# A change to a kernel

A Trainium2 kernel in Tile. Each change is traced through the code before it is run; then its result is given, and at the end why.

## The inputs

From the reference program:

~~~python
D_MODEL = 2048
BATCH = 1
SEQ = 256
DEPTH = 1
CTX_LEN = 256
GRID_W = 64
EPS = 1e-6
MLA_HEADS = 8
MLA_Q_RANK = 512
MLA_KV_RANK = 256
MLA_NOPE = 128
MLA_ROPE = 64
MLA_V = 128
MLA_SCALE = (MLA_NOPE + MLA_ROPE) ** -0.5
ROPE_BASE = 10000.0
Q_BLOCK = 128
DN_HEADS = 8
DN_DK = 128
DN_DV = 128
DN_QKV = DN_HEADS * (2 * DN_DK + DN_DV)
CONV_W = 5
CHUNK = 64
PEER_HEADS = 8
PEER_KEYS = 128
PEER_EXPERTS = PEER_KEYS * PEER_KEYS
PEER_QDIM = 256
PEER_TOPK = 16
PEER_BLOCK = 64
IN_SIZES = (MLA_Q_RANK, MLA_KV_RANK, MLA_ROPE, DN_QKV, DN_HEADS * DN_DV,
            DN_HEADS, DN_HEADS, DN_HEADS, DN_HEADS, D_MODEL, D_MODEL)
D_IN = sum(IN_SIZES)
IN_POINTS = tuple(int(p) for p in np.cumsum(IN_SIZES)[:-1])
kernel_name = 'hybrid_mla_gdn_peer_block'
_drawn_inputs = setup_inputs
def setup_inputs(seed: int = 0) -> dict:
    key = jax.random.key(seed)
    ks = jax.random.split(key, 26)
    f32 = jnp.float32
    L, D = DEPTH, D_MODEL
    def nrm(k, shape, scale=1.0):
        return jax.random.normal(k, shape, f32) * scale
    dt = jnp.exp(jax.random.uniform(ks[14], (L, 2, DN_HEADS), f32, math.log(1e-3), math.log(1e-1)))
    return {
        'x': nrm(ks[0], (BATCH, SEQ, D)),
        'c': nrm(ks[1], (BATCH, D)),
        'ctx': nrm(ks[2], (BATCH, CTX_LEN, D)),
        'c_ctx': nrm(ks[3], (D,)),
        'w_mod': nrm(ks[4], (L, D, 6 * D), 0.5 * D ** -0.5),
        'b_mod': nrm(ks[5], (L, 6 * D), 0.02),
        'norm1_w': 1.0 + nrm(ks[6], (L, D), 0.1),
        'w_in': nrm(ks[7], (L, D, D_IN), D ** -0.5),
        'mla_q_norm_w': 1.0 + nrm(ks[8], (L, MLA_Q_RANK), 0.1),
        'mla_kv_norm_w': 1.0 + nrm(ks[9], (L, MLA_KV_RANK), 0.1),
        'w_uq': nrm(ks[10], (L, MLA_Q_RANK, MLA_HEADS * (MLA_NOPE + MLA_ROPE)), MLA_Q_RANK ** -0.5),
        'w_ukv': nrm(ks[11], (L, MLA_KV_RANK, MLA_HEADS * (MLA_NOPE + MLA_V)), MLA_KV_RANK ** -0.5),
        'dn_conv_w': nrm(ks[12], (L, CONV_W, DN_QKV), CONV_W ** -0.5),
        'dn_a_log': jnp.log(jax.random.uniform(ks[13], (L, 2, DN_HEADS), f32, 1.0, 16.0)),
        'dn_dt_bias': dt + jnp.log(-jnp.expm1(-dt)),
        'dn_norm_w': 1.0 + nrm(ks[15], (L, DN_DV), 0.1),
        'w_branch_a': nrm(ks[16], (L, MLA_HEADS * MLA_V, D), (MLA_HEADS * MLA_V) ** -0.5),
        'w_branch_b': nrm(ks[17], (L, DN_HEADS * DN_DV, D), (DN_HEADS * DN_DV) ** -0.5),
        'w_out': nrm(ks[18], (L, D, D), D ** -0.5),
        'norm2_w': 1.0 + nrm(ks[19], (L, D), 0.1),
        'peer_w_q': nrm(ks[20], (L, D, PEER_HEADS * PEER_QDIM), D ** -0.5),
        'peer_sub_keys': nrm(ks[21], (L, 2, PEER_KEYS, PEER_QDIM // 2), (PEER_QDIM // 2) ** -0.5),
        'peer_u': nrm(ks[22], (L, PEER_EXPERTS, D), D ** -0.5),
        'peer_v': nrm(ks[23], (L, PEER_EXPERTS, D), PEER_HEADS ** -0.5),
        'final_norm_w': 1.0 + nrm(ks[24], (D,), 0.1),
    }
def setup_inputs(seed=0):
    import zlib
    import numpy as np
    out = dict(_drawn_inputs(seed))
    spreads = {}
    factors = {'ctx': 2.772,
     'b_mod': 3.751,
     'norm1_w': 2.863,
     'mla_q_norm_w': 8.0,
     'mla_kv_norm_w': 8.0,
     'w_uq': 3.422,
     'dn_a_log': 2.753,
     'dn_norm_w': 4.518,
     'norm2_w': 6.794,
     'peer_u': 2.672}
    for name, (base, spread) in spreads.items():
        noise = np.random.default_rng([zlib.crc32(name.encode()), seed]).standard_normal(out[name].shape)
        drawn = base * np.exp(spread * noise) if base else spread * noise
        out[name] = __import__('jax').numpy.asarray(drawn.astype(out[name].dtype))
    for name, factor in factors.items():
        out[name] = (out[name] * factor).astype(out[name].dtype)
    return out
~~~

## The kernel

This version passes the check below. Parts that the changes do not touch are left out, as marked.

~~~python
from contextlib import ExitStack
import numpy as np
import concourse.bass as bass
import concourse.tile as tile
from concourse import mybir
from concourse._compat import with_exitstack
F32 = mybir.dt.float32
F32R = mybir.dt.float32r
BF16 = mybir.dt.bfloat16
F16 = mybir.dt.float16
U32 = mybir.dt.uint32
AF = mybir.ActivationFunctionType
OP = mybir.AluOpType
AX = mybir.AxisListType
D = 2048
KB = 16
T = 256
TT = 512
NH = 8
EPS = 1e-6
MLA_SCALE = 192.0 ** -0.5
DK_SCALE = 128.0 ** -0.5
NEG = -1.0e30
WS = 2.0 ** 15
CHUNKS = tuple((k, k + 2) for k in range(0, 16, 2))
C_BMOD, C_N1, C_N2, C_QN, C_KVN, C_CONV, C_DNW, C_ALOG, C_DTB = 0, 96, 112, 128, 132, 134, 254, 255, 256
N_COL = 257
K_ID, K_IOTA, K_I16, K_PERSIST = 0, 128, 256, 272
A_PERM, A_DUPI, A_DUPP, A_COS, A_SIN, A_UF, A_UB, A_SEL = 0, 128, 256, 384, 640, 896, 1024, 1152
A_RM, N_CA = 1168, 1168 + 2 * 128
def shape_constants():
# ... lines 32 to 38 left out
    for m in range(128):
        base, d = m // 32 * 32, m % 32
        if d < 16:
            perm[base + d + 16, m] = -1.0
        else:
            perm[base + d - 16, m] = 1.0
    ca[:, A_PERM:A_PERM + 128] = perm
# ... lines 46 to 53 left out
    for p in range(128):
        d = p % 64
        a = (ang_r if d < 32 else ang_c)[:, d % 16]
        ca[p, A_COS:A_COS + T] = np.cos(a)
        ca[p, A_SIN:A_SIN + T] = np.sin(a)
# ... lines 59 to 63 left out
    for d in range(2):
        low = i[None, :] < i[:, None] if d == 0 else i[None, :] > i[:, None]
        ca[:, A_RM + d * 128:A_RM + (d + 1) * 128] = np.where(low, np.float32(NEG), np.float32(0.0))
    return ck, ca
# ... lines 68 to 83 left out
WIN = win_order()
WIN_AT = {k: i for i, k in enumerate(WIN)}
def col_tiles(w, cols):
    k = w.shape[0] // 128
    c = np.concatenate(cols)
    g = np.take(w, np.maximum(c, 0), axis=1)
    if (c < 0).any():
        g[:, c < 0] = 0
    return np.ascontiguousarray(g.reshape(k, 128, len(cols), 128).transpose(2, 1, 0, 3))
def layout(x, c, ctx, c_ctx, w_mod, b_mod, norm1_w, w_in, mla_q_norm_w, mla_kv_norm_w, w_uq, w_ukv, dn_conv_w,
# ... lines 94 to 101 left out
    a["cc"] = cc
    a["crow"] = np.ascontiguousarray(c[0].reshape(1, D))
    wm = w_mod[0]
    w1 = wm[:, :2 * D].reshape(KB, 128, 2, D)
    for q, (k0, k1) in enumerate(CHUNKS):
        n = (k1 - k0) * 128
        g = 512 // n
        a["wmod1_%d" % q] = np.ascontiguousarray(
            w1[..., k0 * 128:k1 * 128].reshape(KB // g, g, 128, 2 * n).transpose(0, 2, 1, 3)).reshape(KB // g, 128, 1024)
    a["wmod2"] = np.ascontiguousarray(wm[:, 2 * D:].T.reshape(64, 128, D))
    cols = np.zeros((128, N_COL), np.float32)
    cols[:, C_BMOD:C_BMOD + 96] = b_mod[0].reshape(96, 128).T
# ... lines 114 to 147 left out
def tile_block(ctx: ExitStack, tc: tile.TileContext, I, out, dbg=None, upto=99):
    nc = tc.nc
    act, dve, pool, pe, sp = nc.scalar, nc.vector, nc.gpsimd, nc.tensor, nc.sync
    L, R = "left", "right"
    dbg = dbg or (lambda name, ap: None)
    def open_pool(name, bufs=1, side=None, space=None):
        st = ExitStack()
        kw = {}
        if side is not None:
            kw["side"] = side
        if space is not None:
            kw["space"] = space
        ctx.callback(st.close)
        return st.enter_context(tc.tile_pool(name=name, bufs=bufs, **kw)), st
    act.preload_act_table_set("natural_log_exp_and_others")
    kp, _ = open_pool("kp", side=L)
    st = {"extra": None}
    st["pool"], st["stack"] = open_pool("stream", side=L)
    dram, _ = open_pool("dram", space=bass.MemoryType.DRAM)
    ps_open = []
    def psum_pool(name):
        if ps_open:
            ps_open.pop()[1].close()
        ps_open.append(open_pool(name, space=bass.MemoryType.PSUM))
    def bank(tag, bufs):
        return ps_open[0][0].tile([128, 512], F32, name="ps_" + tag, tag=tag, bufs=bufs)
    def mm_ps():
        return bank("mm", 2)
    def d_ps():
        return bank("d", 3)
    def r_ps():
        return bank("r", 2)
    def o_ps():
        return bank("o", 1)
    def load_raw(src, n=1024):
        raw = st["pool"].tile([128, 1024], F32, name="raw", bufs=4)
        dst = raw[:, :n]
        if len(src.shape) == 3:
            dst = dst.rearrange("p (a b) -> p a b", a=src.shape[1])
        sp.dma_start(dst, src)
        return raw[:, :n]
    cnt = {"lo": 0}
    def split(raw):
        ne = st["ne"] if st["extra"] is not None else 0
        p, n = (st["extra"], ne) if cnt["lo"] % (4 + ne) >= 4 else (st["pool"], 4)
        hi = p.tile([128, 512], F32R, name="hi", bufs=n)
        lo = p.tile([128, 512], F32R, name="lo", bufs=n)
        act.copy(hi, raw)
        cnt["lo"] += 1
        dve.tensor_tensor(lo, raw, hi.bitcast(F32), op=OP.subtract)
        return hi, lo
    def unit(src):
        raw = load_raw(src)
        return [split(raw[:, i:i + 512]) for i in range(0, raw.shape[-1], 512)]
    def mm3(o, lhs, rhs, start, stop, shared=False):
        lh, ll = lhs
        rh, rl = rhs
        pe.matmul(o, lh, rh, start=start, stop=False, skip_group_check=shared)
        pe.matmul(o, lh, rl, start=False, stop=False, skip_group_check=shared)
        pe.matmul(o, ll, rh, start=False, stop=stop, skip_group_check=shared)
    def blk(u, i):
        hi, lo = u[i // 4]
        i %= 4
        return hi[:, i * 128:(i + 1) * 128], lo[:, i * 128:(i + 1) * 128]
    ident = kp.tile([128, 128], F32, name="ck")
    sp.dma_start(ident, I["ck"][:, K_ID:K_ID + 128])
    cols = kp.tile([128, N_COL], F32, name="cols")
    sp.dma_start(cols, I["cols"])
    ones = kp.tile([128, 128], F32, name="ones")
    dve.memset(ones, 1.0)
    epsc = kp.tile([128, 1], F32, name="epsc")
    dve.memset(epsc, EPS)
    modc = kp.tile([128, 96], F32, name="modc")
    modx = kp.tile([128, 32], F32, name="modx")
    x1_d = dram.tile([2, 128, D], F32, name="x1_d")
    gate_d = dram.tile([32, 128, T], F32, name="gate_d")
    kr_d = dram.tile([128, TT], F32, name="kr_d")
    a_d = dram.tile([NH, 8, 128, 32], F32, name="a_d")
    q_d = dram.tile([NH, 8, 128, 32], F32, name="q_d")
    yb_d = dram.tile([128, NH, T], F32, name="yb_d")
    cq_d = dram.tile([128, 4, T], F32, name="cq_d")
    crow_d = dram.tile([2, 1024], F32, name="crow_d")
    ckv_d = dram.tile([128, 2, TT], F32, name="ckv_d")
    def rstd_of(o, ss, n, tmp, newton):
        act.activation(o, ss, AF.Ln, bias=epsc, scale=1.0 / n)
        act.activation(o, o, AF.Exp, scale=-0.5)
        if newton:
            dve.tensor_scalar(tmp, ss, -0.5 / n, -0.5 * EPS, op0=OP.mult, op1=OP.add)
            dve.tensor_tensor(tmp, tmp, o, op=OP.mult)
            dve.tensor_tensor(tmp, tmp, o, op=OP.mult)
            dve.scalar_tensor_tensor(o, tmp, 1.5, o, op0=OP.add, op1=OP.mult)
    def sigmoid_of(o, x):
        act.activation(o, x, AF.Abs)
        act.activation(o, o, AF.Exp, scale=-1.0)
        act.activation(o, o, AF.Ln, bias=1.0)
        dve.scalar_tensor_tensor(o, x, 0.0, o, op0=OP.min, op1=OP.subtract)
        act.activation(o, o, AF.Exp)
    hp, st_h = open_pool("hp", side=R)
    h_hi = hp.tile([128, KB, TT], F32R, name="h_hi")
    h_lo = hp.tile([128, KB, TT], F32R, name="h_lo")
    p0, st_0 = open_pool("p0", side=L)
    cc = p0.tile([128, KB, 32], F32, name="cc")
    sp.dma_start(cc, I["cc"])
    sc_ = p0.tile([128, KB, 32], F32, name="sc_")
    sigmoid_of(sc_, cc)
    dve.tensor_tensor(sc_, sc_, cc, op=OP.mult)
    xT = p0.tile([128, KB, TT], F32, name="xT")
    psum_pool("ps1")
    selp = p0.tile([128, 2], F32, name="selp")
    for g in range(4):
        dve.tensor_copy(selp[32 * g:32 * g + 32, :], ident[32 * g:32 * g + 32, 32 * g:32 * g + 2])
    first = [load_raw(I["wmod1_0"][i]) for i in range(4)]
    for k in range(0, KB, 4):
        sp.dma_start(xT[:, k:k + 4], I["xT"][:, k:k + 4])
    ssp = o_ps()
    for k in range(KB):
        sq = p0.tile([128, TT], F32, name="sq", bufs=3)
# ... lines 265 to 269 left out
    rst = p0.tile([128, TT], F32, name="rst")
    tmp0 = p0.tile([128, TT], F32, name="hf", bufs=2)
    rstd_of(rst, ssp, D, tmp0, True)
    EARLY = (("misc",), (("k", 0),), (("v", 0),), (("ckv", 0),), (("ckv", 1),), (("k", 1),))
    early = {}
    wsc = p0.tile([128, 2, KB], F32, name="wsc")
    def x_part(q):
        for k in range(*CHUNKS[q]):
            dve.tensor_tensor(xT[:, k], xT[:, k], rst, op=OP.mult)
    def mod_mm(q, o):
        n = (CHUNKS[q][1] - CHUNKS[q][0]) * 128
        g = 512 // n
        for k in range(KB):
            if k % g == 0:
                raw = first.pop(0) if first else load_raw(I["wmod1_%d" % q][k // g])
            for i in range(2):
                m = (2 * k + (i ^ (k // 2 & 1))) % 4
                at = (k % g) * 2 * n + i * n
                pe.matmul(o[32 * m:32 * m + 32, i * n:i * n + n], sc_[:, k, :], raw[:, at:at + n],
                          start=k < 2, stop=k >= KB - 2, skip_group_check=True)
            if k % g == g - 1:
                yield
    def early_load(q):
# ... lines 293 to 295 left out
        for key in sum(EARLY, ()):
            raw = p0.tile([128, 256], F32, name="wraw", bufs=12)
            sp.dma_start(raw[:, :n], I["win"][WIN_AT[key], :, k0 * 128:k1 * 128])
            hi = p0.tile([128, 256], F32R, name="whi", bufs=12)
            lo = p0.tile([128, 256], F32R, name="wlo", bufs=12)
            act.copy(hi[:, :n], raw[:, :n])
            dve.tensor_tensor(lo[:, :n], raw[:, :n], hi[:, :n].bitcast(F32), op=OP.subtract)
            wq_.append((hi, lo))
        return wq_
    def h_part(q, o):
        k0, k1 = CHUNKS[q]
        nk = k1 - k0
        sb = p0.tile([128, 512], F32, name="msb", bufs=2)
        act.copy(sb, o)
        modp = o
        for j in range(2 * nk):
            pe.matmul(modp[:, 2 * j:2 * j + 2], sb[:, j * 128:(j + 1) * 128], selp, start=True, stop=True)
        mv = modp[:, :4 * nk].rearrange("p (b r) -> p b r", r=2)
        for i in (1, 0):
            a, z = 16 * i + k0, 16 * i + k1
            dve.tensor_tensor(modc[:, a:z], mv[:, i * nk:(i + 1) * nk, 0], cols[:, C_BMOD + a:C_BMOD + z], op=OP.add)
            dve.tensor_tensor(modx[:, a:z], mv[:, i * nk:(i + 1) * nk, 1], cols[:, C_BMOD + a:C_BMOD + z], op=OP.add)
        for i, md in ((0, modx), (1, modc)):
            dve.scalar_tensor_tensor(wsc[:, i, k0:k1], md[:, 16 + k0:16 + k1], 1.0, cols[:, C_N1 + k0:C_N1 + k1],
                                     op0=OP.add, op1=OP.mult)
        for k in range(k0, k1):
            hf = p0.tile([128, TT], F32, name="hf", bufs=2)
            for i, md in ((0, modx), (1, modc)):
                sl = slice(i * T, (i + 1) * T)
                act.activation(hf[:, sl], xT[:, k, sl], AF.Identity, bias=md[:, k:k + 1], scale=wsc[:, i, k:k + 1])
            dve.tensor_copy(h_hi[:, k], hf)
            dve.tensor_tensor(h_lo[:, k], hf, h_hi[:, k].bitcast(F32), op=OP.subtract)
    def early_mm(q, wq_):
        k0, k1 = CHUNKS[q]
        it = iter(wq_)
        for keys in EARLY:
            if q == 0:
                o = (d_ps, d_ps, d_ps, r_ps, r_ps, o_ps)[EARLY.index(keys)]()
                for i, key in enumerate(keys):
                    early[key] = o[:, i * T:i * T + T] if len(keys) > 1 else o
            for i, key in enumerate(keys):
                n = early[key].shape[-1]
                u = next(it)
                for kk in range(k0, k1):
                    s = slice((kk - k0) * 128, (kk - k0 + 1) * 128)
                    mm3(early[key], (u[0][:, s], u[1][:, s]), (h_hi[:, kk, TT - n:], h_lo[:, kk, TT - n:]),
                        kk == 0 and i == 0, kk == 15 and i == len(keys) - 1, len(keys) > 1)
                    yield
    def silu_row(i):
        x = load_raw(I["crow"][:, i * 1024:(i + 1) * 1024].to_broadcast([128, 1024]))
        t = st["pool"].tile([128, 1024], F32, name="raw", bufs=4)
        sigmoid_of(t, x)
        dve.tensor_tensor(st["crow"], x, t, op=OP.mult)
        pool.dma_start(crow_d[i:i + 1], st["crow"][0:1])
    nq = len(CHUNKS)
    bk = mm_ps()
    x_part(0)
    for _ in mod_mm(0, bk):
        pass
    for q in range(nq):
        nb = mm_ps() if q < nq - 1 else None
        gm = mod_mm(q + 1, nb) if q < nq - 1 else iter(())
        ge = early_mm(q - 1, early_load(q - 1)) if q > 0 else iter(())
        for _ in range(2):
            next(gm, None)
        h_part(q, bk)
        bk = nb
        if q < nq - 1:
            x_part(q + 1)
        for i in range(12):
            next(ge, None)
            if i % 2:
                next(gm, None)
        for g in (gm, ge):
            for _ in g:
                pass
    for _ in early_mm(nq - 1, early_load(nq - 1)):
        pass
    dbg("mod", modc[:, 0:32])
    dbg("h_hi", h_hi.bitcast(F32))
    dbg("h_lo", h_lo.bitcast(F32))
    st_0.close()
    if upto < 1:
        return
    macc = kp.tile([128, 64, 2], F32, name="macc")
    mod_todo = [(m, i) for i in range(2) for m in range(48)]
    mod_late = [(m, i) for i in range(2) for m in range(48, 64)]
    def mod_unit(n=1):
        for _ in range(n):
            if not mod_todo:
                return
            m, i = mod_todo.pop(0)
            if (m, i) == (0, 1):
                silu_row(1)
            mod_part(m, i)
            if not mod_todo:
                mod_sum(0, 48)
    def mod_part(m, i):
        raw = load_raw(I["wmod2"][m, :, i * 1024:(i + 1) * 1024])
        dve.scalar_tensor_tensor(raw, raw, 1.0, st["crow"], op0=OP.mult, op1=OP.mult,
                                 accum_out=macc[:, m, i:i + 1])
    def mod_sum(m0, m1):
        mc = modc[:, 32 + m0:32 + m1]
        dve.tensor_tensor(mc, macc[:, m0:m1, 0], macc[:, m0:m1, 1], op=OP.add)
        dve.tensor_tensor(mc, mc, cols[:, C_BMOD + 32 + m0:C_BMOD + 32 + m1], op=OP.add)
    def win_tile(key, n):
        if key in early:
            return early.pop(key)[:, :n]
        o = mm_ps()
        for i in range(2):
            u = unit(I["win"][WIN_AT[key], :, i * 1024:(i + 1) * 1024])
            mod_unit(3 if n == TT else i)
            for k in range(8):
                kk = i * 8 + k
                mm3(o[:, :n], blk(u, k), (h_hi[:, kk, TT - n:], h_lo[:, kk, TT - n:]), kk == 0, kk == 15)
        return o[:, :n]
    dn, st_dn = open_pool("dn", side=L)
    st["extra"], st["ne"] = dn, 3
    st["crow"] = dn.tile([128, 1024], F32, name="crow")
    silu_row(0)
    ka = dn.tile([128, A_RM - A_UF], F32, name="ka")
    pool.dma_start(ka, I["ca"][:, A_UF:A_RM])
    masks = dn.tile([128, 2, 128], BF16, name="masks")
    o1 = win_tile(("ga", 0), T)
    o2 = win_tile(("gb", 0), T)
    raw = load_raw(I["ca"][:, A_RM:A_RM + 256], 256)
    act.copy(masks, raw.rearrange("p (a b) -> p a b", a=2))
    rc = load_raw(I["ca"][:, A_DUPI:A_UF], A_UF - A_DUPI)
    xz = dn.tile([128, 4, 4, 128], F32, name="xz")
    pool.memset(xz, 0.0)
    wz = dn.tile([128, 2, 2, 4, 64], F32, name="wz")
    pool.memset(wz, 0.0)
    identb = dn.tile([128, 128], BF16, name="identb")
    dve.tensor_copy(identb, ident)
    sel = dn.tile([128, 16], F32R, name="sel")
    dve.tensor_copy(sel, ka[:, A_SEL - A_UF:A_SEL - A_UF + 16])
    PRE = {}
    def preconv(kind, h, n):
        s = n // T
        o = win_tile((kind, h), n)
        pre = dn.tile([128, 2, T + 4], F32, name="pre", bufs=3)
        pool.memset(pre[:, :s, 0:2], 0.0)
        pool.memset(pre[:, :s, T + 2:T + 4], 0.0)
        act.copy(pre[:, :s, 2:T + 2], o.rearrange("p (s t) -> p s t", s=s))
        PRE[kind, h] = pre
    def spill(o, dst, sigmoid):
        n = o.shape[-1]
        for i in range(0, n, T):
            g = dn.tile([128, T], F32, name="gst", bufs=2)
            if sigmoid:
                sigmoid_of(g, o[:, i:i + T])
            else:
                act.copy(g, o[:, i:i + T])
            act.dma_start(dst[..., i:i + T], g)
    fills = [(k, i) for i in range(1, 16) for k in ("ga", "gb")] + [("cq", i) for i in range(4)]
    def fill(n):
        for k, i in fills[:n]:
            if k == "cq":
                spill(win_tile((k, i), T), cq_d[:, i], False)
            else:
                spill(win_tile((k, i), T), gate_d[2 * i + (k == "gb")], True)
        del fills[:n]
    F0, F1, FL = 3, 2, (2, 2, 3, 3, 4, 4, 5, 6)
    o = win_tile("misc", TT)
    mis = dn.tile([128, TT], F32, name="acc", bufs=2)
    act.copy(mis[0:64], o[0:64])
    abm = dn.tile([128, TT], F32, name="sgm", bufs=2)
    ab2 = dn.tile([128, TT], F32, name="sgm", bufs=2)
    dtb = cols[64:96, C_DTB:C_DTB + 1]
    nea = dn.tile([128, 1], F32, name="nea")
    act.activation(nea[64:96], cols[64:96, C_ALOG:C_ALOG + 1], AF.Exp)
    dve.tensor_scalar(nea[64:96], nea[64:96], -1.0, None, op0=OP.mult)
    act.activation(abm[64:96], o[64:96], AF.Abs, bias=dtb)
    act.activation(abm[64:96], abm[64:96], AF.Exp, scale=-1.0)
    act.activation(abm[64:96], abm[64:96], AF.Ln, bias=1.0)
    act.activation(ab2[64:96], o[64:96], AF.Relu, bias=dtb)
    dve.tensor_tensor(abm[64:96], abm[64:96], ab2[64:96], op=OP.add)
    dve.tensor_scalar(abm[64:96], abm[64:96], nea[64:96], None, op0=OP.mult)
    sigmoid_of(abm[96:128], o[96:128])
    pt = d_ps()
    for c in range(4):
        pe.transpose(pt[:, c * 64:(c + 1) * 64], abm[64:128, c * 128:(c + 1) * 128], ident[64:128, 64:128])
    abT = dn.tile([128, 4, 64], F32, name="abT")
    dve.tensor_copy(abT, pt[:, :256].rearrange("p (c k) -> p c k", c=4))
    cos, sin = rc[:, A_COS - A_DUPI:A_COS - A_DUPI + T], rc[:, A_SIN - A_DUPI:A_SIN - A_DUPI + T]
    pk = d_ps()
    pe.matmul(pk, rc[0:64, 0:128], mis[0:64, :], start=True, stop=True)
    pk2 = d_ps()
    pe.matmul(pk2[:, :T], rc[0:64, A_DUPP - A_DUPI:A_DUPP - A_DUPI + 128], mis[0:64, T:], start=True, stop=True)
    krs = dn.tile([128, TT], F32, name="acc", bufs=2)
    rt = dn.tile([128, T], F32, name="gst", bufs=2)
    act.copy(krs[:, :T], pk[:, :T])
    dve.tensor_tensor(rt, pk2[:, :T], sin, op=OP.mult)
    dve.tensor_tensor(krs[:, T:], pk[:, T:], cos, op=OP.mult)
    dve.tensor_tensor(krs[:, T:], krs[:, T:], rt, op=OP.add)
    act.dma_start(kr_d, krs)
    for kind, h in (("k", 0), ("v", 0), ("k", 1)):
        preconv(kind, h, TT)
    spill(o1, gate_d[0], True)
    spill(o2, gate_d[1], True)
    ck2 = [win_tile(("ckv", i), TT) for i in range(2)]
    sq2 = [dn.tile([128, TT], F32, name="sgm", bufs=2) for _ in range(2)]
# ... lines 498 to 502 left out
    rsn = dn.tile([128, TT], F32, name="sgm", bufs=2)
    rstd_of(rsn, pn, 256, sq2[1], True)
    for i in range(2):
        for j in range(2):
            g = dn.tile([128, T], F32, name="gst", bufs=2)
# ... lines 508 to 520 left out
    gcs = dn.tile([128, 2, 4, 8], F32, name="gcs")
    ngc = dn.tile([128, 2, 4, 8], F32, name="ngc")
    neg = dn.tile([128, 2, 4, 8], F32, name="neg")
    egl = dn.tile([128, 2, 4, 8], F32, name="egl")
    ekd = dn.tile([128, 2, 4, 8], F32, name="ekd")
# ... lines 526 to 532 left out
    nbt = dn.tile([128, 4, 16], F32, name="nbt")
# ... lines 534 to 541 left out
    grow = dn.tile([128, TT], F32R, name="grow")
# ... lines 543 to 547 left out
    def conv_silu(kind, h, n):
        s = n // T
        if (kind, h) not in PRE:
            preconv(kind, h, n)
        pre = PRE.pop((kind, h))
        acc = dn.tile([128, TT], F32, name="acc", bufs=2)
# ... lines 554 to 558 left out
        sg = dn.tile([128, TT], F32, name="sgm", bufs=2)
# ... lines 560 to 562 left out
    def l2n(y, sg, o, n, scale):
        act.activation(sg, y, AF.Square)
        ss = d_ps()
        pe.matmul(ss[:, :n], ones, sg, start=True, stop=True)
        act.activation(sg, ss[:, :n], AF.Ln, bias=epsc)
        act.activation(sg, sg, AF.Exp, scale=-0.5)
        dve.scalar_tensor_tensor(o, y, scale, sg, op0=OP.mult, op1=OP.mult)
    H = {}
    def head_tiles(h):
        y, sg = conv_silu("k", h, TT)
        kt = dn.tile([128, TT], F32, name="kt", bufs=3)
# ... lines 574 to 578 left out
        vt = dn.tile([128, 4, 128], F32, name="vt", bufs=3)
        act.copy(vt, pv.rearrange("p (c k) -> p c k", c=4))
        y, sg = conv_silu("q", h, T)
        qt = dn.tile([128, T], F32, name="qt", bufs=2)
# ... lines 583 to 588 left out
    ORDER = ((0, 1, 2, 3), (1, 0, 3, 2))
    def stage_a(h):
# ... lines 591 to 595 left out
        kk = dn.tile([128, 4, 128], F32, name="kk", bufs=1)
# ... lines 597 to 601 left out
        qk = dn.tile([128, T], F32, name="t1", bufs=3).rearrange("p (c k) -> p c k", c=2)
        act.copy(qk, pqk[:, :T].rearrange("p (c k) -> p c k", c=2))
        qe, at, A = {}, {}, {}
        ac = dn.tile([128, 8, 32], F32, name="ac", bufs=1)
        for d in range(2):
            pR = d_ps()
            pe.matmul(pR, sel[:, d * 8 + h:d * 8 + h + 1].to_broadcast([128, 128]), grow, start=True, stop=True)
            eg = dn.tile([128, T], F32, name="t1", bufs=3)
            act.activation(eg, pR[:, T:], AF.Exp)
            qe[d] = dn.tile([128, T], F32, name="qe", bufs=4)
# ... lines 612 to 615 left out
            dd = dn.tile([128, 4, 128], F32, name="dd", bufs=1)
            for c in range(4):
                act.activation(dd[:, c], p3[:, c], AF.Exp, bias=ngc[:, d, c, h:h + 1])
            A[d] = dn.tile([128, 4, 128], F32, name="A", bufs=4)
# ... lines 620 to 622 left out
            for b in range(4):
                p = slice(32 * b, 32 * b + 32)
                if d == 0:
                    act.copy(ac[p, 0:4], A[d][p, :, p])
                else:
                    dve.transpose(ac[p, 4:8], A[d][p, :, p])
            at[d] = dn.tile([128, 2, 128], F32, name="at", bufs=4)
# ... lines 630 to 632 left out
    XC = {}
    def solve(h):
        q = dn.tile([128, 32, 32], F32, name="qs", bufs=1)
# ... lines 636 to 638 left out
        for s in range(30, 0, -1):
            w = 31 - s
            tmp = dn.tile([128, 256], F32, name="tq", bufs=1)
# ... lines 642 to 646 left out
        xc = dn.tile([128, 2, 4, 32], F32, name="xc", bufs=2)
        pool.dma_start(xc.rearrange("p d c x -> p (d c) x"), q_d[h].rearrange("e p x -> p e x"))
        XC[h] = xc
    def place(h):
        xc = XC.pop(h)
        z = xz
        for b in range(4):
            p = slice(32 * b, 32 * b + 32)
            tc.keep_in_program_order(act.copy(z[p, 0:2, :, p], xc[p]))
            tc.keep_in_program_order(dve.transpose(z[p, 2:4, :, p], xc[p]))
    def stage_b(h):
        kt, vt, qe, at, A = H.pop(h)
# ... lines 659 to 662 left out
        for d in range(2):
            kd[d] = dn.tile([128, 3, 128], F32, name="kd", bufs=2)
# ... lines 665 to 668 left out
        zs = dn.tile([128, T], F32, name="zs", bufs=1)
        sgz = dn.tile([128, T], F32, name="t1", bufs=3)
# ... lines 671 to 674 left out
        X, XT = (z[:, 0], z[:, 3]), (z[:, 2], z[:, 1])
        for s in range(2):
            n = 32 << s
            at_ = [[(b + n, b) if d == 0 else (b, b + n) for b in range(0, 128, 2 * n)] for d in range(2)]
            def half(x, c, i):
                return x[:, c].rearrange("p (b t n) -> p b t n", t=2, n=n)[:, :, i]
# ... lines 681 to 698 left out
        S = {}
        po = o_ps()
        first = True
        for i in range(4):
            for d in range(2):
# ... lines 704 to 707 left out
                else:
                    pks = r_ps()
                    pe.matmul(pks[:, :128], kt[:, cs], S[d], start=True, stop=True)
                    yt = dn.tile([128, 128], F32, name="y", bufs=2)
# ... lines 712 to 716 left out
                vn = dn.tile([128, 128], F32, name="vn", bufs=3)
# ... lines 718 to 724 left out
                if i < 3:
                    pS = r_ps()
                    pe.matmul(pS[:, :128], kd[d][:, i], vn, start=True, stop=True)
                    sn = dn.tile([128, 128], F32, name="S", bufs=4)
                    if i == 0:
                        dve.tensor_copy(sn, pS[:, :128])
                    else:
                        dve.scalar_tensor_tensor(sn, S[d], egl[:, d, c, h:h + 1], pS[:, :128],
                                                 op0=OP.mult, op1=OP.add)
                    S[d] = sn
        on = dn.tile([128, T], F32, name="t1", bufs=3)
# ... lines 736 to 738 left out
        sq = dn.tile([128, T], F32, name="t1", bufs=3)
# ... lines 740 to 742 left out
        rs = dn.tile([128, T], F32, name="t1", bufs=3)
# ... lines 744 to 752 left out
    for h in range(NH):
# ... lines 754 to 759 left out
        fill(FL[h])
    mod_unit(128)
    dbg("modf", modc)
    st_h.close()
    st_dn.close()
    st["extra"] = None
    if upto < 3:
        return
    b1, st_b1 = open_pool("b1", side=L)
    st["extra"], st["ne"] = b1, 1
    yb_hi = b1.tile([128, NH, T], F32R, name="yb_hi")
    yb_lo = b1.tile([128, NH, T], F32R, name="yb_lo")
    ya_hi = b1.tile([128, NH, T], F32R, name="ya_hi")
    ya_lo = b1.tile([128, NH, T], F32R, name="ya_lo")
    mg = b1.tile([128, KB, T], F32, name="mg")
    xl = b1.tile([128, KB, T], F32, name="xl")
    def load_yb():
        for h in range(NH):
            y = b1.tile([128, T], F32, name="yst", bufs=2)
            sp.dma_start(y, yb_d[:, h])
            act.copy(yb_hi[:, h], y)
            dve.tensor_tensor(yb_lo[:, h], y, yb_hi[:, h].bitcast(F32), op=OP.subtract)
    def branch(i, wn, yh, yl, gi):
        u = unit(I[wn][i])
        o = mm_ps()
        for k in range(8):
            mm3(o[:, :T], blk(u, k), (yh[:, k], yl[:, k]), k == 0, k == 7)
        g = b1.tile([128, T], F32, name="g", bufs=3)
        sp.dma_start(g, gate_d[2 * i + gi])
        return o, g
    ckv_hi = b1.tile([128, 2, TT], F32R, name="ckvh")
    ckv_lo = b1.tile([128, 2, TT], F32R, name="ckvl")
    craw = load_raw(ckv_d.rearrange("p a b -> p (a b)")).rearrange("p (a b) -> p a b", a=2)
    for k in range(2):
        act.copy(ckv_hi[:, k], craw[:, k])
        dve.tensor_tensor(ckv_lo[:, k], craw[:, k], ckv_hi[:, k].bitcast(F32), op=OP.subtract)
    at_, st_at = open_pool("at", side=R)
    ka = at_.tile([128, A_UF], F32, name="ka")
    pool.dma_start(ka, I["ca"][:, :A_UF])
    krd = at_.tile([128, TT], F32, name="krd")
    pool.dma_start(krd, kr_d)
    cos, sin = ka[:, A_COS:A_COS + T], ka[:, A_SIN:A_SIN + T]
    cq = at_.tile([128, 4 * T], F32, name="pT", bufs=1).rearrange("p (k n) -> p k n", k=4)
    pool.dma_start(cq, cq_d)
    sqs = [at_.tile([128, TT], F32, name="e", bufs=3)[:, :T] for _ in range(2)]
# ... lines 805 to 810 left out
    rs = at_.tile([128, TT], F32, name="e", bufs=3)[:, :T]
    rstd_of(rs, p[:, :T], 512, sqs[1], True)
    cq_hi = at_.tile([128, 4, T], F32R, name="cqh")
    cq_lo = at_.tile([128, 4, T], F32R, name="cql")
# ... lines 815 to 819 left out
    for g in range(2):
        kn = at_.tile([128, 4, TT], F32, name="kn")
# ... lines 822 to 827 left out
        vv = at_.tile([128, 4, 4, 128], F32, name="vv")
# ... lines 829 to 836 left out
        qn = at_.tile([128, 4, T], F32, name="qn")
        qr = at_.tile([128, 2, T], F32, name="qr")
        for i in range(3):
            u = unit(I["wuq"][g * 3 + i])
            for j in range(2):
# ... lines 842 to 846 left out
                else:
                    r0 = at_.tile([128, T], F32, name="r0", bufs=1)
# ... lines 849 to 859 left out
        for h in range(4):
            hg = g * 4 + h
            half = slice(64 * (h % 2), 64 * (h % 2) + 64)
            pT = at_.tile([128, 4 * T], F32, name="pT", bufs=1).rearrange("p (k n) -> p k n", k=4)
            for t in range(2):
# ... lines 865 to 868 left out
                sm = at_.tile([128, 4], F32, name="sm", bufs=2)
                dve.tensor_reduce(sm[:, 0:1], s, axis=AX.X, op=OP.max)
                dve.tensor_scalar(sm[:, 1:2], sm[:, 0:1], -MLA_SCALE, None, op0=OP.mult)
                e = at_.tile([128, TT], F32, name="e", bufs=3)
                act.activation(e, s, AF.Exp, bias=sm[:, 1:2], scale=MLA_SCALE, accum_out=sm[:, 2:3])
                dve.reciprocal(sm[:, 3:4], sm[:, 2:3])
                dve.tensor_scalar(e, e, sm[:, 3:4], None, op0=OP.mult)
# ... lines 876 to 886 left out
            if hg % 2 == 1:
                c4 = slice(hg // 2 * 4, hg // 2 * 4 + 4)
                sp.dma_start(xl[:, c4], I["xT"][:, c4, T:])
            for i in (2 * hg, 2 * hg + 1):
                ob, gb = branch(i, "wbb", yb_hi, yb_lo, 1)
                dve.tensor_tensor(mg[:, i], ob[:, :T], gb, op=OP.mult)
    st_at.close()
    hxp, st_hx = open_pool("hxp", side=R)
    hx_hi = hxp.tile([128, KB, T], F32R, name="hx_hi")
    hx_lo = hxp.tile([128, KB, T], F32R, name="hx_lo")
    mgp, st_mg = open_pool("mgp", side=R)
    mg_hi = mgp.tile([128, KB, T], F32R, name="mg_hi")
    mg_lo = mgp.tile([128, KB, T], F32R, name="mg_lo")
# ... lines 900 to 906 left out
    wsc = b1.tile([128, KB], F32, name="wsc")
    dve.scalar_tensor_tensor(wsc, modc[:, 64:80], 1.0, cols[:, C_N2:C_N2 + 16], op0=OP.add, op1=OP.mult)
    for i in range(16):
# ... lines 910 to 917 left out
        sq = b1.tile([128, T], F32, name="sq", bufs=3)
# ... lines 919 to 927 left out
    rs = b1.tile([128, T], F32, name="rs")
    tm = b1.tile([128, T], F32, name="tm")
# ... lines 930 to 935 left out
    for t in range(2):
        for i in range(0, 16, 4):
# ... lines 938 to 940 left out
            xs = b1.tile([128, 512], F32, name="xs", bufs=2)
            act.copy(xs, p)
            pool.dma_start(x1_d[t, :, i * 128:(i + 4) * 128], xs)
    dbg("hx", hx_hi.bitcast(F32))
    st_mg.close()
    st_b1.close()
    st["extra"] = None
    if upto < 5:
        return
    iwt = kp.tile([128, 4, T], F16, name="iwt")
    actp, st_act = open_pool("actp", side=L)
    JS = 72
    iot = actp.tile([128, K_PERSIST - K_IOTA], F32, name="iot")
    sp.dma_start(iot, I["ck"][:, K_IOTA:])
    iota, iota16 = iot[:, 0:128], iot[:, K_I16 - K_IOTA:]
    aa0 = actp.tile([128, JS, T], F32, name="aa0")
    aa1 = actp.tile([128, 128 - JS, T], F32, name="aa1")
    def aslot(j, n=1):
        return aa0[:, j:j + n] if j < JS else aa1[:, j - JS:j - JS + n]
    def slab(j):
        return aslot(j)[:, 0]
    subk = slab(124)
    sp.dma_start(subk.rearrange("p (a b) -> p a b", a=2), I["subk"])
    for i in range(0, 16, 2):
        o = [mm_ps(), mm_ps()]
# ... lines 966 to 974 left out
    def route_bufs(t):
        big, ij = slab(116 + 2 * t), slab(117 + 2 * t)
        return big, ij, big[:, 0:128]
# ... lines 978 to 1011 left out
            dve.max(out=b1_, in_=cf)
            dve.max_index(out=bi[:, 8:16], in_max=b1_, in_values=cf)
            bi2 = sml[:, 144:176].bitcast(U32)
            dve.tensor_scalar(bi2[:, 0:16], bi, 4, None, op0=OP.logical_shift_right)
            dve.tensor_scalar(bi2[:, 16:32], bi, 15, None, op0=OP.bitwise_and)
            dve.tensor_copy(ab, bi2)
            for hf in range(2):
                eq = slab(s0 + 3 + hf).rearrange("p (a b) -> p a b", a=16)
                dve.tensor_tensor(eq, ab[:, hf * 16:hf * 16 + 16][:, :, None].to_broadcast([128, 16, 16]),
                                  iota16[:, None, :].to_broadcast([128, 16, 16]), op=OP.is_equal)
                dve.tensor_tensor(eq, eq, idf[:, hf * 16:hf * 16 + 16][:, None, :].to_broadcast([128, 16, 16]),
                                  op=OP.mult)
                dve.tensor_reduce(ij[:, hf * 128 + h * 16:hf * 128 + h * 16 + 16], eq, axis=AX.X, op=OP.add)
    def route_end(t):
        ts = slice(t * 128, (t + 1) * 128)
        big, ij, bs = route_bufs(t)
        b3 = bs.rearrange("p (h k) -> p h k", h=8)
        dve.tensor_tensor(b3[:, :, 1:16], b3[:, :, 1:16], b3[:, :, 0:1].to_broadcast([128, 8, 15]), op=OP.subtract)
        dve.tensor_tensor(b3[:, :, 0:1], b3[:, :, 0:1], b3[:, :, 0:1], op=OP.subtract)
        act.activation(bs, bs, AF.Exp)
        sm = big[:, 128:136]
        dve.tensor_reduce(sm, b3, axis=AX.X, op=OP.add)
        dve.reciprocal(big[:, 136:144], sm)
        dve.tensor_tensor(b3, b3, big[:, 136:144][:, :, None].to_broadcast([128, 8, 16]), op=OP.mult)
        p = bank("g", 2)
        for i, a in enumerate((ij[:, 0:128], ij[:, 128:256], bs)):
            pe.transpose(p[:, i * 128:(i + 1) * 128], a, ident)
        r1 = slab(84)[:, 0:128]
        q3 = p[:, :384].rearrange("p (a t) -> p a t", a=3)
        act.copy(iwt[:, 0:2, ts], q3[:, 0:2])
        act.activation(iwt[:, 2, ts], q3[:, 2], AF.Copy, scale=WS)
        dve.scalar_tensor_tensor(r1, q3[:, 2], WS, iwt[:, 2, ts], op0=OP.mult, op1=OP.subtract)
        act.copy(iwt[:, 3, ts], r1)
    u_units = []
    def u_load(j):
        if j < 128:
            for hf in range(2):
                u_units.append(unit(I["u"][j, :, hf * 1024:(hf + 1) * 1024]))
    def u_tile(j, o):
        u_load(j + 1)
        for hf in range(2):
            u = u_units.pop(0)
            for k in range(8):
                kk = hf * 8 + k
                mm3(o, blk(u, k), (hx_hi[:, kk], hx_lo[:, kk]), kk == 0, kk == 15)
    gq, st_gq = open_pool("gq", side=L)
    def grid(g, t):
        tile_, j0 = (aa0, 0) if g == 0 else (aa1, JS)
        n = tile_.shape[1]
        p = bank("g", 2)
        pv = p[:, :4 * n].rearrange("p (t j) -> p t j", t=4)
        a = gq.tile([128, 128, 4], F16, name="ga", bufs=2)
        b = gq.tile([128, JS, 4], F16, name="gb", bufs=2)
        bw = gq.tile([128, 2, JS, 4], F16, name="gbw", bufs=2)
        dve.tensor_tensor(a, iota4, iwt[:, 0, t:t + 4][:, None, :].to_broadcast([128, 128, 4]), op=OP.is_equal)
        dve.tensor_tensor(b[:, :n], iota4[:, j0:j0 + n], iwt[:, 1, t:t + 4][:, None, :].to_broadcast([128, n, 4]),
                          op=OP.is_equal)
        dve.tensor_tensor(bw[:, :, :n], b[:, :n][:, None].to_broadcast([128, 2, n, 4]),
                          iwt[:, 2:4, t:t + 4][:, :, None, :].to_broadcast([128, 2, n, 4]), op=OP.mult)
        for i in range(4):
            for w in range(2):
                pe.matmul(pv[:, i], a[:, :, i], bw[:, w, :n, i], start=w == 0, stop=w == 1)
        av = tile_[:, :, t:t + 4].rearrange("p j t -> p t j")
        dve.tensor_tensor(av, av, pv, op=OP.mult)
    iota4 = gq.tile([128, 128, 4], F16, name="iota4")
    dve.tensor_copy(iota4, iota[:, :, None].to_broadcast([128, 128, 4]))
    u_load(0)
    todo = [(route, (t, h)) for t in range(2) for h in range(8)]
    todo.insert(8, (route_end, (0,)))
    todo.append((route_end, (1,)))
    todo1 = [(grid, (0, t)) for t in range(0, T, 4)]
    for j in range(0, 128, 2):
        o = bank("y", 6)
        for i in range(2):
            u_tile(j + i, o[:, i * T:(i + 1) * T])
        act.activation(aslot(j, 2), o.rearrange("p (a t) -> p a t", a=2), AF.Gelu)
        if todo and j % 4 == 0:
            f, a = todo.pop(0)
            f(*a)
        if j >= JS - 2:
            for _ in range(-(-len(todo1) * 2 // (128 - j))):
                f, a = todo1.pop(0)
                f(*a)
    dbg("iw", iwt)
    st_hx.close()
    gp, st_g = open_pool("gp", side=R)
    vv_ = I["v"].rearrange("(i j) d -> i j d", j=128)
    y = [[None] * 4 for _ in range(2)]
    todo1 = [(grid, (1, t)) for t in range(0, T, 4)]
    fs = gp.tile([128, 2, 8], F32, name="fs")
    def wsplit(j):
        wh = gp.tile([128, T], F32R, name="wh", bufs=4)
        wl = gp.tile([128, T], F32R, name="wl", bufs=4)
        act.copy(wh, slab(j))
        dve.tensor_tensor(wl, slab(j), wh.bitcast(F32), op=OP.subtract)
        return wh, wl
    def vmm(j, w, u, c, ts_=(0, 1)):
        for t in ts_:
            ts = slice(t * 128, (t + 1) * 128)
            if j == 0:
                y[t][c] = bank("y", 6) if c < 3 else bank("g", 2)
            mm3(y[t][c], (w[0][:, ts], w[1][:, ts]), u, j == 0, j == 127)
    def fnw_load(c):
        return load_raw(I["fnw"][:, c * 512:(c + 1) * 512].to_broadcast([128, 512]), 512)
    def out_chunk(t, c, fw):
        cs = slice(c * 512, (c + 1) * 512)
        tmp = gx.tile([128, 512], F32, name="ft", bufs=2)
        dve.tensor_tensor(tmp, y[t][c], g2r[:, cs], op=OP.mult)
        dve.tensor_tensor(x1[:, t, cs], x1[:, t, cs], tmp, op=OP.add)
        act.activation(tmp, x1[:, t, cs], AF.Square, accum_out=fs[:, t, c:c + 1])
        (pool if c < 3 else dve).tensor_tensor(x1[:, t, cs], x1[:, t, cs], fw, op=OP.mult)
    v_units = {}
    def v_load(j):
        if j < 128:
            w = wsplit(j)
            u = unit(vv_[:, j, 0:1024])
            if j % 2 == 0:
                v_units["c2"] = load_raw(vv_[:, j:j + 2, 1024:1536])
            u.append(split(v_units["c2"][:, 512 * (j % 2):512 * (j % 2) + 512]))
            v_units[j] = w, u
    v_load(0)
    for j in range(128):
        w, u = v_units.pop(j)
        v_load(j + 1)
        for c in range(3):
            vmm(j, w, u[c], c)
        if j < JS - 6:
            for _ in range(-(-len(todo1) // (JS - 6 - j))):
                f, a = todo1.pop(0)
                f(*a)
        elif j < 124 and mod_late and j % 3 != 2:
            m, i = mod_late.pop(0)
            if m == 48:
                st["crow"] = gp.tile([128, 1024], F32, name="crow")
                sp.dma_start(st["crow"], crow_d[i:i + 1].to_broadcast([128, 1024]))
            mod_part(m, i)
            if not mod_late:
                mod_sum(48, 64)
    st_gq.close()
    gx, st_gx = open_pool("gx", side=R)
    g2r = gx.tile([128, D], F32, name="g2r")
    x1 = gx.tile([128, 2, D], F32, name="x1")
    act.activation(fs[:, 0, 5:6], epsc, AF.Sqrt)
    for t in range(2):
        sp.dma_start(x1[:, t], x1_d[t])
    for i in range(0, 16, 4):
        p = bank("g", 2)
        for j in range(4):
            pe.transpose(p[:, j * 128:(j + 1) * 128], modc[:, 80 + i + j:81 + i + j].to_broadcast([128, 128]), ident)
        act.activation(g2r[:, i * 128:(i + 4) * 128], p, AF.Copy, scale=1.0 / WS)
    last = []
    for j in range(0, 128, 2):
        u = unit(vv_[:, j:j + 2, 1536:2048])
        for i in range(2):
            last.append((j + i, wsplit(j + i), u[i]))
        if j < 124 or j == 126:
            for t in range(2):
                for l in last:
                    vmm(*l, 3, (t,))
            last = []
        if j in (8, 16, 24):
            fw = fnw_load(j // 8 - 1)
            for t in range(2):
                out_chunk(t, j // 8 - 1, fw)
        if j == 120:
            fw = fnw_load(3)
    for t in range(2):
        out_chunk(t, 3, fw)
        f = fs[:, t]
        dve.tensor_reduce(f[:, 4:5], f[:, 0:4], axis=AX.X, op=OP.add)
        dve.tensor_scalar(f[:, 4:5], f[:, 4:5], 1.0 / D, EPS, op0=OP.mult, op1=OP.add)
        act.activation(f[:, 5:6], f[:, 4:5], AF.Sqrt)
        dve.reciprocal(f[:, 6:7], f[:, 5:6])
        dve.tensor_tensor(f[:, 7:8], f[:, 6:7], f[:, 6:7], op=OP.mult)
        dve.tensor_tensor(f[:, 7:8], f[:, 7:8], f[:, 4:5], op=OP.mult)
        dve.tensor_scalar(f[:, 7:8], f[:, 7:8], -0.5, 1.5, op0=OP.mult, op1=OP.add)
        dve.tensor_tensor(f[:, 6:7], f[:, 6:7], f[:, 7:8], op=OP.mult)
        for c in range(2):
            xs = x1[:, t, c * 1024:(c + 1) * 1024]
            if c == 0:
                act.activation(xs, xs, AF.Copy, scale=f[:, 6:7])
            else:
                dve.tensor_scalar(xs, xs, f[:, 6:7], None, op0=OP.mult)
            sp.dma_start(out[t * 128:(t + 1) * 128, c * 1024:(c + 1) * 1024], xs)
    st_gx.close()
    st_g.close()
    st_act.close()
    st["stack"].close()
def kernel(**inputs):
    import concourse.bacc as bacc
    from concourse.bass_utils import run_bass_kernel_spmd
    arrays = layout(**{k: np.asarray(v) for k, v in inputs.items()})
    nc = bacc.Bacc("TRN2", target_bir_lowering=False, num_devices=1)
    ins = {k: nc.dram_tensor("in_" + k, a.shape, mybir.dt.from_np(a.dtype), kind="ExternalInput").ap()
           for k, a in arrays.items()}
    out = nc.dram_tensor("out", (T, D), F32, kind="ExternalOutput").ap()
    with tile.TileContext(nc) as tc:
        tile_block(tc, ins, out)
    r = run_bass_kernel_spmd(nc, [{"in_" + k: a for k, a in arrays.items()}], core_ids=[0])
    return r.results[0]["out"].reshape(1, T, D)
~~~

## The check

Each version is built for the chip and then run in the instruction-level simulator with its race detector on. The run must end, and the outputs must be finite and agree with the reference within bounds. A version can fail by a data race, a semaphore race, a deadlock, NaN or inf, wrong values, a read of memory that it has not written, or a refusal by the build. The simulator fills memory that was never written with NaN and refuses most reads of bytes that still belong to an earlier tile. Tile gives a tile its slot at its first write; tiles of one tag take their slots in the order in which the code first writes them, while other ready work may be reordered; a deadlock over slots is found when the kernel is built.

## Change 1, to the kernel above

~~~diff
--- before.py
+++ after.py
@@ -390,10 +390,16 @@
             mod_part(m, i)
             if not mod_todo:
                 mod_sum(0, 48)
-    def mod_part(m, i):
-        raw = load_raw(I["wmod2"][m, :, i * 1024:(i + 1) * 1024])
-        dve.scalar_tensor_tensor(raw, raw, 1.0, st["crow"], op0=OP.mult, op1=OP.mult,
-                                 accum_out=macc[:, m, i:i + 1])
+    def mod_part(m, i, pool_=None):
+        if pool_ is None:
+            raw = load_raw(I["wmod2"][m, :, i * 1024:(i + 1) * 1024])
+        else:
+            raw = pool_.tile([128, 1024], F32, name="mraw", bufs=3)
+            sp.dma_start(raw, I["wmod2"][m, :, i * 1024:(i + 1) * 1024])
+        ins = dve.scalar_tensor_tensor(raw, raw, 1.0, st["crow"], op0=OP.mult, op1=OP.mult,
+                                       accum_out=macc[:, m, i:i + 1])
+        if pool_ is not None:
+            tc.keep_in_program_order(ins)
     def mod_sum(m0, m1):
         mc = modc[:, 32 + m0:32 + m1]
         dve.tensor_tensor(mc, macc[:, m0:m1, 0], macc[:, m0:m1, 1], op=OP.add)
@@ -404,7 +410,7 @@
         o = mm_ps()
         for i in range(2):
             u = unit(I["win"][WIN_AT[key], :, i * 1024:(i + 1) * 1024])
-            mod_unit(3 if n == TT else i)
+            mod_unit(2 if n == TT else i)
             for k in range(8):
                 kk = i * 8 + k
                 mm3(o[:, :n], blk(u, k), (h_hi[:, kk, TT - n:], h_lo[:, kk, TT - n:]), kk == 0, kk == 15)
@@ -1098,6 +1104,7 @@
     vv_ = I["v"].rearrange("(i j) d -> i j d", j=128)
     y = [[None] * 4 for _ in range(2)]
     todo1 = [(grid, (1, t)) for t in range(0, T, 4)]
+    lt, st_lt = open_pool("lt", side=R)
     fs = gp.tile([128, 2, 8], F32, name="fs")
     def wsplit(j):
         wh = gp.tile([128, T], F32R, name="wh", bufs=4)
@@ -1142,12 +1149,13 @@
         elif j < 124 and mod_late and j % 3 != 2:
             m, i = mod_late.pop(0)
             if m == 48:
-                st["crow"] = gp.tile([128, 1024], F32, name="crow")
+                st["crow"] = lt.tile([128, 1024], F32, name="crow")
                 sp.dma_start(st["crow"], crow_d[i:i + 1].to_broadcast([128, 1024]))
-            mod_part(m, i)
+            mod_part(m, i, lt)
             if not mod_late:
                 mod_sum(48, 64)
     st_gq.close()
+    st_lt.close()
     gx, st_gx = open_pool("gx", side=R)
     g2r = gx.tile([128, D], F32, name="g2r")
     x1 = gx.tile([128, 2, D], F32, name="x1")
~~~

### Trace

1. Hunks in order.
   - (a) `mod_part` gains `pool_=None`. With a pool it takes a tile tagged "mraw" (bufs=3, [128,1024] F32, 4096 B per partition) and loads it on `sp`. The DVE result then goes to `tc.keep_in_program_order`.
   - (b) `win_tile` calls `mod_unit(2 ...)` instead of 3 for n == TT.
   - (c) A pool `lt` opens on the right after `gp`.
   - (d) The late `crow` moves from `gp` to `lt`, and the late calls pass `lt`.
   - (e) `st_lt.close()` follows `st_gq.close()`.
   - PSUM tags and hand-written semaphores are not touched.

2. Default path of `mod_part`. `mod_unit` calls `mod_part(m, i)`, so `pool_` is None and the old `load_raw` line runs. The operands are the same and `ins` goes unused. Nothing changes here except when it is called.

3. Does the slower rate leave units undone? `mod_todo` holds 96 entries.
   - The TT tiles that are not early are probably k2..k7 and v1..v7, 13 tiles with two halves each, so about 52 units. The T tiles give one each: 2 + 34 fills + 8 q + 8 z, so about 52. The sum is near 104, against 130 before.
   - The callers in `head_tiles` and in the head loop are left out, so the exact count is not certain. It does not matter: `mod_unit(128)` stands before `st_dn.close()` and pops whatever remains, and the last pop runs `mod_sum(0, 48)`.
   - The first reader of `modc[:, 64:80]` is `wsc`, in the later `b1` part.

4. Does `silu_row(1)` still come between the two halves? It is tied to `(m, i) == (0, 1)`, the 49th pop, whatever the rate. It overwrites `st["crow"]` after the 48 products that read row 0, and after the DMA of row 0 into `crow_d[0:1]`. Tile tracks these as accesses to one tile. It needs two "raw" slots of four. The long-lived raw `rc` is last read in the krs block. By then only a few units have run (one each from ga0 and gb0, since misc is early), so the 49th is well past it. Row 1 of `crow_d` is written by the drain at the latest, long before the late load.

5. Late loop trips. `mod_late` holds 32 entries: m=48..63 with i=0, then i=1.
   - The branch needs j >= 66, j < 124 and j % 3 != 2. Of the 58 values 66..123, 19 (68, 71, ..., 122) are skipped, leaving 39, which is at least 32.
   - First trip, j=66: m=48, i=0. `crow` is taken from `lt` and loaded from `crow_d[0:1]`, then mraw slot 0 is loaded and multiplied.
   - Fourth trip, j=70: m=51. mraw slot 0 is taken again, and its DMA waits for the product of m=48.
   - 17th trip, j=90: m=48, i=1. A second `crow` tile under the one slot must wait for the 16 products of i=0, all earlier in code.
   - 32nd trip, j=112: m=63, i=1. `mod_sum(48, 64)` follows.
   - All of `macc[:, 48:64, :]` is written before it is summed. `modc[:, 80:96]` is written before the later transposes read it.

6. Are the operands legal? `sp.dma_start(raw, I["wmod2"][m, :, ...])` moves a [128,1024] block into a [128,1024] tile, with no cast. The DVE instruction has both SBUF inputs starting at partition 0, so the different-quadrant hazard in the Trainium skill's page on VectorE does not arise. `place` already passes a DVE instruction's return value to the same ordering call.

7. Can the order pin close a cycle?
   - Plain program order is not itself feasible over slots here. `v_load(j + 1)` takes three "hi" and three "lo" before `vmm(j, ...)` frees the three of j, and each tag has four slots.
   - So tiles two and three of j+1 must wait for PE work traced later in that iteration. The DVE subtractions of `v_load(j + 1)` therefore wait for `vmm(j)`.
   - The pinned product of trip j is traced after both. If it stays behind every earlier DVE instruction, it waits for those subtractions, which wait for `vmm(j)`, which needs only units loaded earlier. None of them needs the product of trip j or anything after it.
   - Had the product been traced between `v_load(j + 1)` and `vmm(j)`, with PE needing it, there would be a loop; PE never reads mraw, `macc` or `crow` in this stretch.

8. Other direction: later DVE work held behind the pinned product. At j=70 the product needs `crow` and its mraw DMA, and that DMA needs only the product three trips back. At j=90 the `crow` reload needs the products through i=0, m=63. If the `sp` queue holds mraw loads among raw loads, those raw loads wait for splits of earlier units, which close as in step 7. The new private tag also takes late loads out of the shared four "raw" slots, including the one that `v_units["c2"]` keeps over two trips. No back edge appears.

9. Space in the v loop, bytes per partition.
   - kp is about 5184, stream 16384 + 8192 + 8192 = 32768.
   - actp: 576 + 73728 + 57344 = 131648.
   - gq: 2048 + 1152 + 2304 + 1024 = 6528.
   - gp: 64 + 4096 + 4096 = 8256.
   - lt: 4096 + 12288 = 16384.
   - The total is about 200768 against about 208 KiB, leaving about 12 KiB. A hidden actp tile in `route` could be at most small, since the earlier gx phase came near 210600 with `crow` in gp.
   - The new gx phase drops that `crow`: 5184 + 32768 + 131648 + 8256 + 28672 = 206528.

10. Stack order and reuse. On the right, `gp` opens, then `lt`; `lt` closes before `gx` opens, so closing is last in, first out. `fs`, `wh` and `wl` are taken from `gp` after `lt` opens; the code likewise takes `macc` and `iwt` from `kp` with `stream` open above it. Can `x1` or `g2r` land on mraw or `crow` bytes still read? Tile releases a tile only after all its accessors, so the loads into `x1` wait for the last products. After the close nothing names `lt` tiles: `st["crow"]` is not read again, and `mod_sum` used `macc`.

11. Weighing. No fault was found: all units run, both `crow` rows are written before use, and space fits. The riskiest new access is the pinned DVE product over the mraw ring. It is closed by its place after `vmm(j, w, u[c], c)` in the trip, so everything ahead of it can finish without it. What remains uncertain is the builder's exact handling of `keep_in_program_order`. The forecast is that the version passes.

Verdict before the run: it passes the check (chance of passing: 86 in 100).

### Result

The version passed the check.

## Why change 1 passed

A near version was refused by the build:

~~~text
ValueError: Not enough space for pool "gx" with 28 kb per partition, max_allocated=0 in MemoryType.SB. There was 18.15625 kb per partition left
  Pool allocated at kernel.py:161
  line 1213, in kernel: tile_block(tc, ins, out)
~~~

From that version to this one:

~~~diff
--- before.py
+++ after.py
@@ -397,6 +397,8 @@
             raw = pool_.tile([128, 1024], F32, name="mraw", bufs=3)
             sp.dma_start(raw, I["wmod2"][m, :, i * 1024:(i + 1) * 1024])
-        dve.scalar_tensor_tensor(raw, raw, 1.0, st["crow"], op0=OP.mult, op1=OP.mult,
-                                 accum_out=macc[:, m, i:i + 1])
+        ins = dve.scalar_tensor_tensor(raw, raw, 1.0, st["crow"], op0=OP.mult, op1=OP.mult,
+                                       accum_out=macc[:, m, i:i + 1])
+        if pool_ is not None:
+            tc.keep_in_program_order(ins)
     def mod_sum(m0, m1):
         mc = modc[:, 32 + m0:32 + m1]
@@ -1103,4 +1105,5 @@
     y = [[None] * 4 for _ in range(2)]
     todo1 = [(grid, (1, t)) for t in range(0, T, 4)]
+    lt, st_lt = open_pool("lt", side=R)
     fs = gp.tile([128, 2, 8], F32, name="fs")
     def wsplit(j):
@@ -1147,10 +1150,11 @@
             m, i = mod_late.pop(0)
             if m == 48:
-                st["crow"] = gp.tile([128, 1024], F32, name="crow")
+                st["crow"] = lt.tile([128, 1024], F32, name="crow")
                 sp.dma_start(st["crow"], crow_d[i:i + 1].to_broadcast([128, 1024]))
-            mod_part(m, i, gp)
+            mod_part(m, i, lt)
             if not mod_late:
                 mod_sum(48, 64)
     st_gq.close()
+    st_lt.close()
     gx, st_gx = open_pool("gx", side=R)
     g2r = gx.tile([128, D], F32, name="g2r")
~~~

The place the message names is SBUF at `gx`, which needs `g2r` 8192 + `x1` 16384 + two `ft` buffers 4096 = 28672 B, the message's 28 kb. In the near version the late tiles sat in `gp`: `crow` 4096 + three `mraw` 12288 = 16384 B. `gp` closes only at the end, because `fs`, `wh` and `wl` are still needed beside `gx`, so those bytes stayed reserved. The message gives 18.15625 kb = 18592 B left, 10080 B short.

The version moves both tags to `lt` and runs `st_lt.close()` before `open_pool("gx", side=R)`. That returns 16384 B: 34976 B left, 6304 B spare after `gx`. `lt` opened after `gp` on the same side, so it closes first. The last late product comes at j=112, and nothing names an `lt` tile after the close.

The rule, that an open pool keeps its bytes, comes from the message together with the pool code. Before the change only `crow` was extra in `gp`: 30880 B left, 2208 B spare.

The near version stopped at allocation, so its run shows nothing about `keep_in_program_order`. Whether the version would pass without that pin is not run.

On a chip. No chip run of this version is shown, and a pass in the simulator leaves that open.

The trace in hindsight. Steps 9 and 10 decided it: the space sum and the close before `gx`.

Step 9's printed tiles give 206528 B in the `gx` phase. With these sizes the message implies a limit of about 212,800 B, a little under 212992 B, and no hidden tile. Its margin of about 12 KiB in the v loop becomes about 12064 B.

Step 3's unit count rested partly on left-out lines, though `mod_unit(128)` closes it. Step 7 guessed what the pin orders. The result settles that this pin makes no slot deadlock and that the pools fit.

To carry over. When late tiles are added to a pool that stays open into a later phase, add their buffers to that phase's sum; if they do not fit, check that their own pool closes after its last use and before the next pool opens.
